# A change to a kernel

A Trainium2 kernel in Tile. Each change is traced through the code before it is run; then its result is given, and at the end why.

## The inputs

From the reference program:

~~~python
D_MODEL = 2048
BATCH = 1
SEQ = 256
DEPTH = 1
HEAD_DIM = 128
DIL_GROUPS = ((128, 1), (512, 4), (2048, 16))
HEADS_PER_DIL_GROUP = 4
N_HEADS_A = HEADS_PER_DIL_GROUP * len(DIL_GROUPS)
N_HEADS_B = 4
WIDTH_A = N_HEADS_A * HEAD_DIM
WIDTH_B = N_HEADS_B * HEAD_DIM
A_OUT = HEADS_PER_DIL_GROUP * HEAD_DIM
D_IN = 3 * WIDTH_A + 3 * WIDTH_B + 2 * D_MODEL
D_FF = 5632
CONV_WIDTH = 3
PLE_DIM = 256
BLOCK = 128
RMS_EPS = 1e-6
ALIBI_MAX = 8.0
N_Q_HEADS = 16
N_KV_HEADS = 2
HEAD_DIM_2 = 64
Q_PER_KV = N_Q_HEADS // N_KV_HEADS
WINDOW = 128
ATTN_WIDTH = N_Q_HEADS * HEAD_DIM_2
KV_WIDTH = N_KV_HEADS * HEAD_DIM_2
SSM_GROUP = 16
SSM_GROUPS = 32
SSM_WIDTH = SSM_GROUP * SSM_GROUPS
SSM_STATE = 64
DT_MIN = 0.001
DT_MAX = 0.1
IN_COLS = ATTN_WIDTH + 2 * KV_WIDTH + SSM_WIDTH + 2 * D_MODEL
NEG_BIG = -1e30
_drawn_inputs = setup_inputs
def setup_inputs(seed=0):
    out = dict(first_inputs(seed))
    for name, value in second_inputs(seed + 1).items():
        if name != "x":
            out[name + "_2"] = value
    return out
def setup_inputs(seed=0):
    import zlib
    import numpy as np
    out = dict(_drawn_inputs(seed))
    spreads = {}
    factors = {'conv_b': 6.741,
     'attn_norm_g_2': 8.0,
     'b_in_2': 8.0,
     'attn_sinks_2': 8.0,
     'ssm_a_re_2': 64.0,
     'ssm_a_im_2': 64.0,
     'ssm_log_dt_2': 64.0,
     'ssm_b_re_2': 64.0,
     'ssm_b_im_2': 64.0,
     'ssm_c_re_2': 64.0,
     'ssm_c_im_2': 64.0,
     'b_glu_2': 8.0,
     'ffn_norm_g_2': 5.733,
     'conv_b_2': 8.0,
     'final_norm_g_2': 7.775}
    for name, (base, spread) in spreads.items():
        noise = np.random.default_rng([zlib.crc32(name.encode()), seed]).standard_normal(out[name].shape)
        drawn = base * np.exp(spread * noise) if base else spread * noise
        out[name] = __import__('jax').numpy.asarray(drawn.astype(out[name].dtype))
    for name, factor in factors.items():
        out[name] = (out[name] * factor).astype(out[name].dtype)
    return out
~~~

## The kernel

This version passes the check below. Parts that the changes do not touch are left out, as marked.

~~~python
import math
from collections import deque
from contextlib import ExitStack
import numpy as np
import concourse.bass as bass
import concourse.tile as tile
from concourse import mybir
F32 = mybir.dt.float32
F32R = mybir.dt.float32r
BF16 = mybir.dt.bfloat16
I32 = mybir.dt.int32
AF = mybir.ActivationFunctionType
OP = mybir.AluOpType
AX = mybir.AxisListType
PSUM = bass.MemoryType.PSUM
D = 2048
DFF = 5632
EPS = 1e-6
BIG = 3e32
NB = DFF // 512
RAW_BUFS = 4
HL_BUFS = 4
LEAD = 3
T4_BUFS = 25
SLOW_BUDGET = 1.7
DEBT = 4.0
WARM = (4, 2, 3)
FIRST_SIZES = [1, 1, 2, 2, 2]
X_PIECES = {0: [0], 2: [1], 3: [2], 4: [3], 5: [4, 5], 6: [6, 7]}
BG_AT_ONCE = 2
def shape_constants():
    i = np.arange(128)
    d = (i[:, None] - i[None, :]).astype(np.float64)
    blocks = []
    for dil in (1, 4, 16):
        diag = np.where((d >= 0) & (d % dil == 0), d, BIG)
        off = d + 128
        off = np.where((off % dil == 0) & ((off <= 128) if dil == 1 else True), off, BIG)
        blocks += [off, diag]
    tri = (i[:, None] >= i[None, :]).astype(np.float64)
    ones = np.ones((128, 128))
    before = np.where(i[:, None] < i[None, :], 0.0, -1e30)
    neg = np.concatenate([before, np.zeros((128, 128)), before], 1)
    diag2 = np.where(d >= 0, d, BIG)
    off2 = np.where(d < 0, d + 128, BIG)
    par = np.zeros((128, 128))
    par[:, 0] = (i // 16) % 2 == 0
    par[:, 1] = (i // 16) % 2 == 1
    return np.concatenate(blocks + [tri, ones, neg, off2, diag2, np.eye(128), par], 1).astype(np.float32)
C_DIST, C_TRI, C_ONES, C_NEG, C_D2, C_ID, C_PAR = 0, 768, 896, 1024, 1408, 1664, 1792
SLOPES_1 = np.exp2(-8.0 * np.arange(1, 13, dtype=np.float32) / np.float32(12)).astype(np.float32)
SLOPES_2 = np.exp2(-8.0 * np.arange(1, 17, dtype=np.float32) / np.float32(16)).astype(np.float32)
def operand(x):
    return x[:, 0], x[:, 1], x
class Unit:
    def __init__(self, chunks, n, evac, pre=None, turned=False, mid=None, tail=0):
        self.mid, self.tail, self.kept = mid, tail, []
        self.chunks, self.n, self.evac, self.pre, self.turned = chunks, n, evac, pre, turned
        self.kh = 1024 // n if turned else 2
        self.banks = n // 128 if turned else 2
    def matmuls(self, nc, ps, ops, hi, lo, first, end, left):
        nk, n = len(ops), self.n
        if left < self.tail:
            self.kept.append((ops, hi, lo, first, end))
            for t in range(2 if end else 0):
                for x in self.kept:
# ... lines 67 to 71 left out
        if end:
            order.sort(key=lambda kt: kt[1])
        half = len(order) // 2
        self.products(nc, ps, ops, hi, lo, first, end, order[:half])
        if self.mid and end:
            self.mid(ps)
        self.products(nc, ps, ops, hi, lo, first, end, order[half:])
    def products(self, nc, ps, ops, hi, lo, first, end, order):
        nk, n = len(ops), self.n
        for k, t in order:
            xh, xl, both = ops[k]
            s = slice(t * 128, t * 128 + 128)
            start, stop = first and k == 0, end and k == nk - 1
            if self.turned:
                nc.tensor.matmul(ps[t], hi[:, k, s], both, start=start, stop=False)
                nc.tensor.matmul(ps[t][:, 0:256], lo[:, k, s], xh, start=False, stop=stop)
            else:
                o = ps[t][:, :n]
                nc.tensor.matmul(o, xl[:, s], hi[:, k, :n], start=start, stop=False)
                nc.tensor.matmul(o, xh[:, s], hi[:, k, :n], start=False, stop=False)
                nc.tensor.matmul(o, xh[:, s], lo[:, k, :n], start=False, stop=stop)
class Prog:
    def __init__(self, tc, ctx, ins, out, tap=None):
        self.tc, self.nc, self.ins, self.out = tc, tc.nc, ins, out
        self.tap = tap or (lambda *a: None)
        pool = lambda name, bufs=1, **k: ctx.enter_context(tc.tile_pool(name=name, bufs=bufs, **k))
        self.p_raw = pool("raw", RAW_BUFS)
        self.p_hl = pool("hl", HL_BUFS)
        self.p_t4 = pool("t4", T4_BUFS)
        self.p_b16 = pool("b16", 2)
        self.p_row = pool("row", 2)
        self.p_sm = pool("sm", 4)
        self.p_c = pool("const", 1)
        self.p_acc = pool("acc", 4, space=PSUM)
        self.p_tp = pool("tp", 2, space=PSUM)
        self.p_ms = pool("ms", 2, space=PSUM)
        self.items = []
        self.fg = deque()
        self.bg = deque()
        self.slow = deque()
        self.born = {}
        self.hs = 0
        self.budget = SLOW_BUDGET
        self.XT = {}
        self.n = 0
        self.pre_dma = {}
    def name(self, s):
        self.n += 1
        return f"{s}_{self.n}"
    def t4(self, shape, dt=F32, name="t"):
        return self.p_t4.tile(shape, dt, name=self.name(name), tag="t4")
    def b16(self, shape, name="b"):
        return self.p_b16.tile(shape, F32, name=self.name(name), tag="b16")
    def sm(self, shape, name="s", dt=F32, bufs=4):
        return self.p_sm.tile(shape, dt, name=self.name(name), tag=f"sm{name}", bufs=bufs)
    def const(self, shape, name, dt=F32):
        return self.p_c.tile(shape, dt, name=name)
    def tp(self, shape):
        return self.p_tp.tile(shape, F32, name=self.name("tp"), tag="tp")
    def ms(self, shape):
        return self.p_ms.tile(shape, F32, name=self.name("ms"), tag="ms")
    def advance(self, q):
        while q:
            try:
                next(q[0])
                return
            except StopIteration:
                q.popleft()
    def job(self, gen):
        self.fg.append(gen)
        self.born[gen] = self.hs
    def charge(self, cost):
        self.budget -= cost
    def stage(self, q, job):
        try:
            self.charge(next(job) or 0)
        except StopIteration:
            q.remove(job)
    def step(self, moved):
        for _ in range(2 if len(self.fg) > 2 else 1):
            if not moved and self.fg and self.born[self.fg[0]] < self.hs:
                self.stage(self.fg, self.fg[0])
        for job in list(self.bg)[:BG_AT_ONCE]:
            self.stage(self.bg, job)
        while self.slow and self.budget > 0:
            try:
                cost = next(self.slow[0])
            except StopIteration:
                self.slow.popleft()
                continue
            if not cost:
                break
            self.budget -= cost
        self.budget = min(SLOW_BUDGET, max(self.budget, -DEBT) + SLOW_BUDGET)
    def need(self, key):
        while key not in self.XT:
            if self.fg:
                self.advance(self.fg)
            else:
                assert self.bg or self.slow, f"nothing makes {key}"
                self.advance(self.bg or self.slow)
        return self.XT[key]
    def ahead(self, keys):
        moved = False
        for k in keys[self.hs:self.hs + 2]:
            if any(x not in self.XT for x in k):
                self.advance(self.fg)
                moved = True
        return moved
    def wait(self, *keys):
        while any(k not in self.XT for k in keys):
            yield
    def drain(self, q):
        while q:
            self.advance(q)
    def unit(self, w, k0, nk, n0, n, xt, evac, pre=None, sizes=None, turned=False, mid=None, tail=0):
        chunks, c = [], 0
        sizes = list(sizes or [])
        while c < nk:
            m = sizes.pop(0) if sizes else min(2048 // n if turned else 4, nk - c)
            chunks.append((w, k0 + c * 128, m, n0, n, [(xt, c + a) if isinstance(xt, str) else xt[c + a] for a in range(m)]))
            c += m
        self.items.append(Unit(chunks, n, evac, pre, turned, mid, tail))
    def call(self, fn):
        self.items.append(fn)
    def run(self, setup):
# ... lines 198 to 202 left out
        raws, his, los = {}, {}, {}
        st = dict(dma=0, half=0)
        def dma(upto):
            while st["dma"] < min(upto, len(chunks)):
                i = st["dma"]
                w, k0, m, n0, n, _ = chunks[i][2]
                if i in self.pre_dma:
                    self.pre_dma[i]()
                kc = 2 * chunks[i][0].kh
                shape = [128, kc, 2048 // kc]
                raw = self.p_raw.tile(shape, F32, name=f"raw{i}", tag="raw")
                nc.sync.dma_start(raw[:, :m, :n], w[k0:k0 + m * 128, n0:n0 + n].rearrange("(k p) n -> p k n", p=128))
                raws[i] = raw
                st["dma"] += 1
        def split(upto):
            while st["half"] < min(upto, len(halves)):
                s = st["half"]
                ci, h = halves[s]
                m, n = chunks[ci][2][2], chunks[ci][2][4]
                kh = chunks[ci][0].kh
                e = min(kh, m - h)
                hi = self.p_hl.tile([128, kh, 1024 // kh], F32R, name=f"hi{s}", tag="hi")
                lo = self.p_hl.tile([128, kh, 1024 // kh], F32R, name=f"lo{s}", tag="lo")
                raw = raws[ci][:, h:h + e, :n]
                nc.scalar.activation(hi[:, :e, :n], raw, AF.Copy)
                nc.vector.tensor_tensor(lo[:, :e, :n], raw, hi[:, :e, :n].bitcast(F32), op=OP.subtract)
                his[s], los[s] = hi, lo
                st["half"] += 1
                if h + kh >= m:
                    del raws[ci]
        dma(RAW_BUFS)
        for u in self.items:
            if not isinstance(u, Unit):
# ... lines 236 to 240 left out
            for i, c in enumerate(u.chunks):
                _, _, m, _, n, xt = c
                for h in range(0, m, u.kh):
                    ops = [self.need(x) for x in xt[h:h + u.kh]]
                    split(self.hs + 1)
                    if ps is None:
                        ps = [self.p_acc.tile([128, 512], F32, name=self.name("acc"), tag="acc")
# ... lines 248 to 253 left out
                    split(nxt)
                    dma((halves[nxt][0] if nxt < len(halves) else len(chunks)) + RAW_BUFS)
                    self.hs += 1
                    if end:
                        u.evac(ps if u.turned else [p[:, :u.n] for p in ps])
                    self.step(self.ahead(keys))
        self.drain(self.fg)
        self.drain(self.bg)
        self.drain(self.slow)
    def transpose(self, out, in_):
        n = in_.shape[0]
        self.nc.tensor.transpose(out, in_, self.ident[:n, :n])
    def cols(self, specs, ahead=2, wait=3):
        nc = self.nc
        pend = deque()
        for spec in list(specs) + [None] * ahead:
            if spec is not None:
                rows, dst = spec
                r = self.p_row.tile([128, 128], F32, name=self.name("rows"), tag="rows", bufs=3)
# ... lines 273 to 284 left out
    def row_bcast(self, vec):
        r = self.p_row.tile([128, 512], F32, name=self.name("gb"), tag="gb")
        n = vec.shape[-1]
        self.nc.gpsimd.dma_start(r[:, :n], bass.AP(tensor=vec.tensor, offset=vec.offset, ap=[[0, 128], [1, n]]))
        return r
    def split_to(self, dst, src):
        hi, lo = dst
        self.nc.scalar.activation(hi, src, AF.Copy)
        self.nc.vector.tensor_tensor(lo, src, hi.bitcast(F32), op=OP.subtract)
    def xt_job(self, name, kt0, X, gain=None, nk=4):
        nc = self.nc
        for a0 in range(0, nk, 2):
# ... lines 297 to 302 left out
            if gain is None:
                self.split_to((xt[:, :m, 0], xt[:, :m, 1]), ps[:, :m])
            else:
                for a in range(m):
                    k = kt0 + a0 + a
                    nc.scalar.activation(xt[:, a, 0], ps[:, a], AF.Copy, scale=gain[:, k:k + 1])
                for a in range(m):
                    k = kt0 + a0 + a
                    nc.vector.scalar_tensor_tensor(xt[:, a, 1], ps[:, a], gain[:, k:k + 1], xt[:, a, 0].bitcast(F32),
                                                   op0=OP.mult, op1=OP.subtract)
            for a in range(m):
                self.XT[name, kt0 + a0 + a] = operand(xt[:, a])
            yield
    def rstd_begin(self, ss):
        v = self.sm([128, 2], "v")
        self.nc.vector.tensor_reduce(v, ss[:, :, 0:3], axis=AX.X, op=OP.add)
        self.nc.vector.tensor_scalar(v, v, 0.5 / D, 0.5 * EPS, op0=OP.mult, op1=OP.add)
        return v
    def rstd(self, ss, v, name, urgent=True, cols=(0, 1)):
        nc = self.nc
        e = nc.vector if urgent else nc.gpsimd
# ... lines 324 to 326 left out
        nc.vector.scalar_tensor_tensor(v, ss[:, :, 3], 0.5 / D, v, op0=OP.mult, op1=OP.add)
        y = self.sm([128, n], "y", I32)
        e.tensor_scalar(y, v.bitcast(I32), -0.5, float(0x5F3759DF - (1 << 22) - (1 << 31)), op0=OP.mult, op1=OP.add)
        y = y.bitcast(F32)
        out = self.const([128, n], name)
        for it in range(3):
            t = self.sm([128, n], "nt")
            y2 = out if it == 2 else self.sm([128, n], "ny")
            if urgent:
                for c in [slice(c, c + 1) for c in range(n)]:
                    e.scalar_tensor_tensor(t[:, c], y[:, c], v[:, c], y[:, c], op0=OP.mult, op1=OP.mult)
                for c in [slice(c, c + 1) for c in range(n)]:
                    e.scalar_tensor_tensor(y2[:, c], t[:, c], -1.5, y[:, c], op0=OP.add, op1=OP.mult)
            else:
# ... lines 341 to 346 left out
    def square(self, ss, t, j, x):
        junk = self.p_row.tile([128, 512], BF16, name=self.name("junk"), tag="junk", bufs=1)
        self.nc.scalar.activation(junk[:, :x.shape[-1]], x, AF.Square, accum_out=ss[:, t, j:j + 1])
    def rows(self, r):
        p = self.tp([128, 2, 128])
        for t in range(2):
            self.transpose(p[:, t], r[:, t:t + 1].to_broadcast([128, 128]))
        o = self.p_row.tile([128, 2, 128], F32, name=self.name("R"), tag="gb")
        self.nc.scalar.activation(o, p, AF.Copy)
        return o.rearrange("p t n -> p (t n)")[:, None, :].to_broadcast([128, 2, 256])
    def sum_parts(self, o, ps):
        for a in range(2):
            self.nc.scalar.activation(o[:, a], ps[a][:, 256:512], AF.Copy)
        for a in range(2):
            self.nc.vector.tensor_tensor(o[:, a], o[:, a], ps[a][:, 0:256], op=OP.add)
    def evac_scaled(self, ps, rstd, name):
        o = self.t4([128, 2, 512], name=name)
        for t in range(2):
            self.nc.scalar.activation(o[:, t, :], ps[t], AF.Copy, scale=rstd[:, t:t + 1])
        return o
def first_block(P):
    nc, I = P.nc, P.ins
    w_in = I["w_in"][0]
    S = {}
    C = I["shape_consts"]
    tok = lambda ap: ap.rearrange("(t p) n -> p t n", p=128)
    def setup():
# ... lines 374 to 376 left out
        P.ident = P.const([128, 128], "ident")
        nc.sync.dma_start(P.ident, C[:, C_ID:C_ID + 128])
        def warm_up(n):
            p = P.ms([128, 512])
            for _ in range(n):
                nc.tensor.matmul(p, warm[:, 0, :128], warm[:, 1], start=True, stop=True)
        warm_up(WARM[0])
        S["x"] = P.b16([128, 2, D], "x")
        S["ss0"] = P.const([128, 2, 4], "ss0")
        P.g_mix = P.const([128, 16], "g_mix")
        r = P.p_row.tile([128, 128], F32, name=P.name("rows"), tag="rows", bufs=3)
# ... lines 388 to 390 left out
        nc.vector.tensor_copy(P.g_mix, p)
        P.job(x_job())
        warm_up(WARM[1])
        def before_first():
            P.advance(P.fg)
            warm_up(WARM[2])
        P.items.insert(0, before_first)
    def load_x(dst, n0, n):
        nc.sync.dma_start(dst[:, :, n0:n0 + n], tok(I["x"][0])[:, :, n0:n0 + n])
    def x_piece(i):
        for j in X_PIECES[i]:
            load_x(S["x"], 256 * j, 256)
    P.pre_dma = {i: (lambda i=i: x_piece(i)) for i in X_PIECES}
    def x_job():
# ... lines 405 to 407 left out
        for j in range(4):
            for t in range(2):
                P.square(S["ss0"], t, j, S["x"][:, t, j * 512:(j + 1) * 512])
            yield
        r = P.XT["rstd"] = P.rstd(S["ss0"], P.rstd_begin(S["ss0"]), "rstd0", urgent=False)
        P.XT["rstdq"] = P.const([128, 2], "rstdq")
        nc.vector.tensor_scalar(P.XT["rstdq"], r, 1.0 / math.sqrt(128.0), None, op0=OP.mult)
        yield
        S["cB"] = P.t4([128, 640], name="cB")
# ... lines 417 to 421 left out
    def columns():
        rows = lambda ap: ap.rearrange("o (r c) -> (o r) c", c=128)
        P.g_ffn = P.const([128, 16], "g_ffn")
        P.cw1 = P.const([128, 4, 88], "cw1")
        cw = I["conv_w"][0].rearrange("w (r c) -> w r c", c=128)
        specs = [(rows(I["g_ffn_pre"]), P.g_ffn)] + [(cw[w], P.cw1[:, w]) for w in range(3)]
        specs.append((rows(I["conv_b"]), P.cw1[:, 3]))
        yield from P.cols(specs + second_columns(P))
        nc.vector.tensor_scalar(P.bq, P.bq, 0.125, None, op0=OP.mult)
    def alloc_heads(key, how):
        def go():
            S[key] = how()
        return go
    def rows(q):
        if ("R", q) not in S:
            S["R", q] = P.rows(P.need("rstdq" if q else "rstd"))
        return S["R", q]
    def qk(key, n0, q, sizes=None):
        def evac(ps, i):
            o = S[key][:, 2 * i:2 * i + 2]
            P.sum_parts(o, ps)
            def job():
                nc.vector.tensor_tensor(o, o, rows(q), op=OP.mult)
                if i:
                    P.XT[key] = True
                yield
            P.job(job())
        def both(ps):
            for i in range(2):
                evac(ps[2 * i:2 * i + 2], i)
        if sizes:
            P.unit(w_in, 0, 16, n0, 512, "u", both, sizes=sizes, turned=True)
        else:
            for i in range(2):
                P.unit(w_in, 0, 16, n0 + 256 * i, 256, "u", lambda ps, i=i: evac(ps, i), turned=True)
    def vv(key, n0):
        def evac(ps):
            for t in range(2):
                nc.scalar.activation(S[key][:, t], ps[t], AF.Copy, scale=P.need("rstd")[:, t:t + 1])
            P.XT[key] = True
        P.unit(w_in, 0, 16, n0, 512, "u", evac)
    def heads4(name):
        return P.t4([128, 4, 256], name=name)
# ... lines 465 to 478 left out
        nc.scalar.activation(sp, sp, AF.Exp, scale=-1.0)
        nc.scalar.activation(sp, sp, AF.Ln, bias=1.0)
# ... lines 481 to 502 left out
    def start_stick():
        P.bg.extend(stick(h) for h in range(4))
    def dilated(s, qt):
        yield from P.wait(*[f"{c}a{g}" for g in range(3) for c in "qkv"])
        nk = 1 + qt
        n = 3 * nk * 128
        sc = P.t4([128, n], name="sc")
        qs = slice(qt * 128, (qt + 1) * 128)
# ... lines 511 to 524 left out
        nc.scalar.activation(sc, sc, AF.Exp, bias=m[:, 0:1], accum_out=m[:, 1:2])
# ... lines 526 to 529 left out
        pt = P.t4([128, n], name="pt")
# ... lines 531 to 550 left out
    P.setup = setup
    for key, n0 in (("qb", 4608), ("kb", 5120)):
        P.call(alloc_heads(key, lambda key=key: heads4(key)))
# ... lines 554 to 558 left out
    def alloc_A():
        big = [P.b16([128, 4, 1024], "qkv") for _ in range(2)]
        for i, key in enumerate(A_keys):
            buf = big[i // 4][:, i % 4] if i < 8 else P.t4([128, 1024], name=key)
            S[key] = buf.rearrange("p (h t) -> p h t", h=2 if key[0] == "v" else 4)
# ... lines 564 to 570 left out
    def gate_unit(c, j):
        def evac(ps):
            gates[c, j] = P.evac_scaled(ps, P.need("rstd"), "g" + c)
        P.unit(w_in, 0, 16, 6144 + (2048 if c == "b" else 0) + 512 * j, 512, "u", evac)
    def branch(c, j):
        def pre():
            g = gates[c, j]
            nc.scalar.activation(g, g, AF.Sigmoid)
        def evac(ps):
            g = gates[c, j]
            for t in range(2):
                nc.vector.tensor_tensor(g[:, t], g[:, t], ps[t], op=OP.mult)
            if c == "b":
                ga = gates.pop(("a", j))
                nc.vector.tensor_tensor(ga, ga, g, op=OP.add)
                gates.pop(("b", j))
                P.job(P.xt_job("mix", 4 * j, ga))
# ... lines 588 to 598 left out
    def start_out():
        S["ss1"] = P.const([128, 2, 4], "ss1")
        S["ss2"] = P.const([128, 2, 4], "ss2")
        P.h = P.b16([128, 2, D], "h")
        for j in range(4):
            load_x(P.h, 512 * j, 512)
        pe = P.t4([128, 2, 256], name="p")
        nc.gpsimd.dma_start(pe, tok(I["p"][0, 0]))
        P.job(P.xt_job("p", 0, pe, nk=2))
    def out_unit(j):
        def pre():
            S["gb", j] = P.row_bcast(I["g_mix_post"][0, 512 * j:512 * (j + 1)])
# ... lines 611 to 628 left out
        def add(i):
            if i < 8:
                f, c = fs(i // 2), slice(256 * (i % 2), 256 * (i % 2) + 256)
                for t in range(2):
                    if i >= 6:
                        nc.vector.tensor_tensor(f[:, t, c], f[:, t, c], gb[:, c], op=OP.mult)
                    hi = P.h[:, t, 256 * i:256 * i + 256]
                    nc.vector.scalar_tensor_tensor(hi, f[:, t, c], rstd[:, t:t + 1], hi, op0=OP.mult, op1=OP.add)
# ... lines 637 to 647 left out
    def norm_job(gb):
        yield from normed("h", S["rstd1"], lambda j: fgs[j], gb, P.g_ffn)
        fgs.clear()
        P.XT["rstd_f"] = P.rstd(S["ss2"], P.rstd_begin(S["ss2"]), "rstd2", urgent=False)
        yield
    P.e = {}
    def e_unit(j):
        def evac(ps):
            P.e[j] = P.t4([128, 2, 512], name="e")
            for t in range(2):
                nc.scalar.activation(P.e[j][:, t], ps[t], AF.Copy)
            P.charge(9)
        P.unit(I["w_ple_in"][0], 0, 2, 512 * j, 512, "p", evac, mid=(lambda ps: P.advance(P.fg)) if j % 2 else None)
# ... lines 661 to 665 left out
    def start_ffn():
        S["f"] = P.b16([128, 2, D], "f")
# ... lines 668 to 694 left out
    P.ss_x2 = None
    def ple_unit(j):
        def evac(ps):
# ... lines 698 to 702 left out
            for t in range(2):
                nc.scalar.activation(g[:, t], ps[t], AF.Sigmoid)
                nc.vector.tensor_tensor(g[:, t], g[:, t], e[:, t], op=OP.mult)
                nc.vector.tensor_tensor(hj[:, t], hj[:, t], g[:, t], op=OP.add)
            def job():
                yield from P.xt_job("x2", 4 * j, hj, P.g_attn)
                for t in range(2):
                    P.square(P.ss_x2, t, j, hj[:, t])
                if j == 3:
                    P.XT["rstd_x2"] = P.rstd(P.ss_x2, P.rstd_begin(P.ss_x2), "rstd4", urgent=False)
                yield
# ... lines 714 to 717 left out
def ffn(P, w_up, w_down, xt, rstd, cw, gelu, conv_value, down, last_pre, before_last=None, last_how={}):
    nc = P.nc
    R = {}
    def rows():
        if not R:
            R[0] = P.rows(rstd())
        return R[0]
    def conv(src, dst, f):
        c = cw()
        for a in range(2):
            nc.scalar.activation(dst[:, a], src[:, a], AF.Identity, scale=c[:, 2, f + a:f + a + 1],
                                 bias=c[:, 3, f + a:f + a + 1])
        for a in range(2):
            for w, sh in ((1, 1), (0, 2)):
                nc.vector.scalar_tensor_tensor(dst[:, a, sh:], src[:, a, :256 - sh], c[:, w, f + a:f + a + 1],
                                               dst[:, a, sh:], op0=OP.mult, op1=OP.add)
    def features(ps):
        o = P.t4([128, 2, 2, 256], name="up")
        P.sum_parts(o[:, 0], ps)
        return o
    G = {}
    def gate_evac(b):
        def evac(ps):
            o = features(ps)
            def job():
                src, dst = o[:, 0], o[:, 1]
                nc.vector.tensor_tensor(src, src, rows(), op=OP.mult)
                conv(src, dst, 2 * b)
                yield
                nc.scalar.activation(dst, dst, gelu)
                G[b] = dst
            P.job(job())
        return evac
    def value_evac(b):
        def evac(ps):
            o = features(ps)
            def job():
                g = G.pop(b)
                v = o[:, 0]
# ... lines 757 to 769 left out
    def ups(b):
        cols = (0, DFF) if conv_value else (DFF, 0)
        if b == 0:
            P.unit(w_up, 0, 16, cols[0], 512, xt, lambda ps: [gate_evac(i)(ps[2 * i:2 * i + 2]) for i in range(2)], turned=True)
        for i in (2 * b, 2 * b + 1):
            if b:
                P.unit(w_up, 0, 16, cols[0] + 256 * i, 256, xt, gate_evac(i), turned=True)
            P.unit(w_up, 0, 16, cols[1] + 256 * i, 256, xt, value_evac(i), turned=True)
    def downs(b0, b1):
        for j in range(4):
            P.unit(w_down, b0 * 512, 4 * (b1 - b0), 512 * j, 512,
                   [(xt + "g", 4 * b0 + k) for k in range(4 * (b1 - b0))],
                   lambda ps, j=j: down(ps, j, b0 == 0, b1 == NB),
                   (lambda j=j: last_pre(j)) if b1 == NB else None,
                   **(last_how if b1 == NB and j == 3 else {}))
# ... lines 785 to 793 left out
    if before_last:
        P.call(before_last)
    for b in (9, 10):
        ups(b)
    downs(8, 11)
def second_columns(P):
    nc, I = P.nc, P.ins
    rows = lambda ap: ap.rearrange("o (r c) -> (o r) c", c=128)
    P.g_attn = P.const([128, 16], "g_attn")
    P.g_ffn2 = P.const([128, 16], "g_ffn2")
    P.cw2 = P.const([128, 4, 44], "cw2")
    P.bq = P.const([128, 8], "bq")
    P.bu = P.const([128, 4], "bu")
    P.bk = P.const([128, 2], "bk")
    P.dskip = P.const([128, 4], "dskip")
    cw = I["conv_w_2"][0].rearrange("w (r c) -> w r c", c=128)
    b = I["b_in_2"]
    kb = b[0, 1024:1152]
    kb = bass.AP(tensor=kb.tensor, offset=kb.offset, ap=[[64, 2], [0, 2], [1, 64]])
    P.sinks = P.const([128, 16], "sinks")
    P.bv = P.const([128, 128], "bv")
    for dst, src in ((P.sinks, I["attn_sinks_2"][0]), (P.bv, b[0, 1152:1280])):
        nc.gpsimd.dma_start(dst, bass.AP(tensor=src.tensor, offset=src.offset, ap=[[0, 128], [1, src.shape[0]]]))
    return [(rows(I["attn_norm_g_2"]), P.g_attn), (rows(I["ffn_norm_g_2"]), P.g_ffn2)] + \
        [(cw[w], P.cw2[:, w]) for w in range(3)] + \
        [(rows(I["conv_b_2"]), P.cw2[:, 3]), (rows(b[:, 0:1024]), P.bq), (rows(b[:, 1280:1792]), P.bu),
         (rows(I["ssm_d_2"]), P.dskip), ((kb, lambda r: r[:2].rearrange("k (d e) -> k d e", d=2)), P.bk)]
def second_block(P):
    nc, I = P.nc, P.ins
    w_in, b_in = I["w_in_2"][0], I["b_in_2"][0]
    S = {}
    C = I["shape_consts"]
    rstd = lambda: P.need("rstd_x2")
    def ssm_params():
        w = P.t4([128, 64, 16], name="ssmw")
        n_used = [0]
        def col():
            n_used[0] += 1
            return w[:, n_used[0] - 1]
# ... lines 833 to 835 left out
        a_re, a_im, dt = col(), col(), col()
        r2 = P.sm([128, 2], "ldt")
        nc.gpsimd.dma_start(r2[:16], I["ssm_log_dt_2"][0].rearrange("(s q) -> s q", q=2))
        par = P.sm([128, 2], "par")
        nc.gpsimd.dma_start(par, C[:, C_PAR:C_PAR + 2])
        L = P.t4([128, 1024], name="Lbc")
        Lb = L[:, 0:512].rearrange("p (i s h) -> p i s h", i=2, s=16)
# ... lines 843 to 848 left out
        r = P.p_row.tile([128, 128], F32, name=P.name("rows"), tag="rows", bufs=3)
        nc.gpsimd.tensor_copy(r[:16].rearrange("s (q p) -> s q p", q=2), r2[:16, :, None].to_broadcast([16, 2, 64]))
        yield
        yield
        p = P.tp([128, 16])
        P.transpose(p, r[:16])
        nc.scalar.activation(dt, p, AF.Exp)
        yield
        mag, th, k, t = col(), col(), col(), col()
        tt(t, a_re, dt, OP.mult)
        nc.scalar.activation(mag, t, AF.Exp)
        tt(th, a_im, dt, OP.mult)
        ts(k, th, 1.0 / (2 * math.pi), 12582912.0, OP.mult, OP.add)
# ... lines 862 to 870 left out
        for a in (t, th):
            ts(a, a, pi, -pi, OP.min, OP.max)
        yield
        nc.scalar.activation(sin, th, AF.Sin)
        nc.scalar.activation(cos, t, AF.Sin)
        tab = P.t4([128, 1024], name="tab")
        PW = S["PW"] = tab[:, 0:512].rearrange("p (r i j) -> p r i j", r=2, i=16)
        AR = S["AR"] = tab[:, 512:832].rearrange("p (c l h r i) -> p c l h r i", c=2, l=5, h=2, r=2)
# ... lines 879 to 896 left out
        yield
        zb = lambda z: z[:, :, None].to_broadcast([128, 16, 16])
        BP = P.t4([128, 2, 16, 32], name="BP")
        nc.gpsimd.memset(BP, 0.0)
# ... lines 901 to 906 left out
        for q in range(2):
            ps = slice(64 * q, 64 * q + 64)
            for ri, op in ((0, OP.subtract), (1, OP.add)):
                tt(BP[ps, ri, :, 16 * q:16 * q + 16], m[ps, 2 * ri], m[ps, 2 * ri + 1], op)
        yield
        yield
        BT = S["BT"] = P.t4([128, 2, 4, 128], name="BT")
        for ri in range(2):
            p = P.ms([128, 512])
            for kt in range(4):
                P.transpose(p[:, kt * 128:(kt + 1) * 128], BP[:, ri, 4 * kt:4 * kt + 4, :].rearrange("p s h -> p (s h)"))
            nc.scalar.activation(BT[:, ri], p, AF.Copy)
            yield
        CP = P.t4([128, 2, 4, 2, 64], name="CP")
        for ri in range(2):
            for q in range(2):
                ts(CP[:, ri, :, q], Lc[:, ri], par[:, q:q + 1], 1.0 - 2.0 * ri, OP.mult, OP.mult)
        CT = S["CT"] = P.t4([128, 2, 4, 128], name="CT")
        yield
        yield
        for ri in range(2):
            p = P.ms([128, 512])
            for kt in range(4):
                P.transpose(p[:, kt * 128:(kt + 1) * 128], CP[:, ri, kt].rearrange("p q e -> p (q e)"))
            nc.scalar.activation(CT[:, ri], p, AF.Copy)
            yield
        def cmul(o, a, b, tmp):
            (orr, oi), (xr, xi), (yr, yi) = o, a, b
            tt(tmp[0], xr, yr, OP.mult)
            tt(tmp[1], xi, yi, OP.mult)
            tt(tmp[2], xr, yi, OP.mult)
            tt(tmp[3], xi, yr, OP.mult)
            tt(orr, tmp[0], tmp[1], OP.subtract)
            tt(oi, tmp[2], tmp[3], OP.add)
        for n in (1, 2, 4, 8):
            tmp = [m[:, i, :, 0:n] for i in range(4)]
            top = [PW[:, ri, :, n - 1:n].to_broadcast([128, 16, n]) for ri in range(2)]
            cmul([pw(ri, n + 1, 2 * n) for ri in range(2)], [pw(ri, 1, n) for ri in range(2)], top, tmp)
            yield
        cur = (PW[:, 0, :, 15], PW[:, 1, :, 15])
        for lev in range(5):
            src = (PW[:, 0, :, 0], PW[:, 1, :, 0]) if lev == 0 else cur
            for hf in range(2):
                s8 = slice(8 * hf, 8 * hf + 8)
                for ri in range(2):
                    nc.gpsimd.tensor_copy(AR[:, 0, lev, hf, ri], src[0][:, s8])
# ... lines 953 to 957 left out
            yield
        P.XT["ssm"] = True
        yield
    P.ssm_params = ssm_params
    def ssm():
# ... lines 963 to 966 left out
        for hf in range(2):
            X = P.b16([128, 2, 8, 16, 16], "xs")
            for i in range(8):
                kt, sub = 2 * hf + i // 4, i % 4
                rows = slice(32 * sub, 32 * sub + 32)
                p = P.ms([128, 2, 256])
                for ri in range(2):
                    nc.tensor.matmul(p[:, ri], BT[rows, ri, kt], uT[rows, kt], start=True, stop=True)
                nc.scalar.activation(X[:, :, i].rearrange("p r b j -> p r (b j)"), p, AF.Copy)
                yield
            m = P.t4([128, 1024], name="scan")
            m2 = P.t4([128, 1024], name="scan")
            def level(lev, src, dst):
                n = src.shape[-1]
                A = [AR[:, c, lev, hf, :, :, None].to_broadcast([128, 2, 8, n]) for c in range(2)]
                v = [z[:, :16 * n].rearrange("p (r i b) -> p r i b", r=2, i=8) for z in (m, m2)]
                tt(v[0], A[0], src, OP.mult)
                tt(v[1], A[1], src, OP.mult)
                yield 0.7
                tt(dst, dst, v[0], OP.add)
                for ri in range(2):
                    tt(dst[:, ri], dst[:, ri], v[1][:, 1 - ri], OP.add)
# ... lines 989 to 991 left out
            for lev in range(1, 5):
                d = 1 << (lev - 1)
                yield from level(lev, X[:, :, :, 0:16 - d, 15], X[:, :, :, d:16, 15])
                yield 0.9
            for i0 in (0, 4):
                sh = [128, 4, 15, 15]
                v = [z[:, :900].rearrange("p (i b j) -> p i b j", i=4, b=15) for z in (m, m2)]
                c = [X[:, ri, i0:i0 + 4, 0:15, 15:16].to_broadcast(sh) for ri in range(2)]
                a = [PW[:, ri, 8 * hf + i0:8 * hf + i0 + 4, None, 0:15].to_broadcast(sh) for ri in range(2)]
                x = [X[:, ri, i0:i0 + 4, 1:16, 0:15] for ri in range(2)]
                for ro, ra, rc, op in ((0, 0, 0, OP.add), (0, 1, 1, OP.subtract), (1, 0, 1, OP.add), (1, 1, 0, OP.add)):
                    z = v[ra]
# ... lines 1004 to 1009 left out
            for kt in (2 * hf, 2 * hf + 1):
                p = P.ms([128, 256])
                for sub in range(4):
                    i = 4 * (kt - 2 * hf) + sub
                    o = p[32 * sub:32 * sub + 32]
                    for ri in range(2):
                        nc.tensor.matmul(o, CT[:, ri, kt, 32 * sub:32 * sub + 32],
                                         X[:, ri, i].rearrange("p b j -> p (b j)"), start=ri == 0, stop=ri == 1)
                nc.vector.scalar_tensor_tensor(y[:, kt], uT[:, kt], P.dskip[:, kt:kt + 1], p, op0=OP.mult, op1=OP.add)
# ... lines 1019 to 1021 left out
        for k0 in (0, 2):
            t = P.t4([128, 2, 2, 256], F32R, "ys")
            P.split_to((t[:, :, 0], t[:, :, 1]), y[:, k0:k0 + 2])
            for a in range(2):
                P.XT["ys", k0 + a] = operand(t[:, a])
        yield
    def features(ps, key, dst, scale, bias):
        tk = P.evac_scaled(ps, rstd(), "tk")
        def job():
            for a0 in (0, 2):
                pt = P.tp([128, 2, 256])
                for a in range(2):
                    for t in range(2):
                        P.transpose(pt[:, a, t * 128:(t + 1) * 128], tk[:, t, (a0 + a) * 128:(a0 + a + 1) * 128])
                for a in range(2):
                    k = a0 + a
                    nc.scalar.activation(dst()[:, k], pt[:, a], AF.Identity, scale=scale, bias=bias(k))
                yield
            P.XT[key] = True
        P.job(job())
    def proj(n0, n, evac, pre=None):
        P.unit(w_in, 0, 16, n0, n, "x2", evac, pre)
    def alloc(key, shape):
        def go():
            S[key] = P.t4(shape, name=key)
        P.call(go)
    P.call(lambda: P.slow.append(ssm()))
    alloc("uT", [128, 4, 256])
    proj(1280, 512, lambda ps: features(ps, "uT", lambda: S["uT"], 1.0, lambda k: P.bu[:, k:k + 1]))
    def kv_evac(ps):
        tk = P.t4([128, 2, 2, 2, 64], name="ktok")
        for t in range(2):
            for d in range(2):
                nc.scalar.activation(tk[:, t, :, d], ps[t][:, 0:128].rearrange("p (k e) -> p k e", k=2), AF.Copy,
                                     scale=rstd()[:, t:t + 1])
            nc.vector.scalar_tensor_tensor(S["v"][:, t * 128:(t + 1) * 128], ps[t][:, 128:256], rstd()[:, t:t + 1],
                                           P.bv, op0=OP.mult, op1=OP.add)
        def job():
            pt = P.tp([128, 2, 256])
            for g in range(2):
                for t in range(2):
                    P.transpose(pt[:, g, t * 128:(t + 1) * 128], tk[:, t, g].rearrange("p d e -> p (d e)"))
            for g in range(2):
                nc.scalar.activation(S["kd"][:, g], pt[:, g], AF.Identity, bias=P.bk[:, g:g + 1])
            P.XT["kd"] = True
            yield
        P.job(job())
    def alloc_kv():
        t = P.t4([128, 1024], name="kv")
        S["v"] = t[:, 256:512]
        S["kd"] = t[:, 512:1024].rearrange("p (a n) -> p a n", a=2)
        S["d2"] = t[:, 0:256]
        nc.gpsimd.dma_start(S["d2"], C[:, C_D2:C_D2 + 256])
    P.call(alloc_kv)
    proj(1024, 256, kv_evac)
    def window(g, hq, qt):
        yield from P.wait("kd", f"q{g}")
        nk = 1 + qt
        w = nk * 128
        qs = slice(qt * 128, qt * 128 + 128)
        q, kd, v = S[f"q{g}"], S["kd"], S["v"]
        h0 = 8 * g + 4 * hq
        sc = P.t4([128, 4, w], name="sc2")
        dist = S["d2"][:, 256 - w:256]
        for par in range(2):
            p = P.ms([128, 2, w])
            half = slice(64 * par, 64 * par + 64)
            for i in range(2):
                nc.tensor.matmul(p[:, i], q[half, 2 * hq + i, qs], kd[half, g, 0:w], start=True, stop=True)
            for i in range(2):
                h = 2 * i + par
                nc.vector.scalar_tensor_tensor(sc[:, h], dist, -float(SLOPES_2[h0 + h]), p[:, i],
                                               op0=OP.mult, op1=OP.add)
            yield 0.33 * nk
        per = 4 // nk
        st = P.sm([128, 4, 4], "st")
        sink = P.sinks[:, h0:h0 + 4]
        m, l, e, r = st[:, 0], st[:, 1], st[:, 2], st[:, 3]
        nc.vector.tensor_reduce(m, sc, axis=AX.X, op=OP.max)
        nc.vector.tensor_tensor(m, m, sink, op=OP.max)
        nc.vector.tensor_tensor(e, sink, m, op=OP.subtract)
        nc.vector.tensor_scalar(m, m, -1.0, None, op0=OP.mult)
        for i in range(4):
            nc.scalar.activation(sc[:, i], sc[:, i], AF.Exp, bias=m[:, i:i + 1], accum_out=l[:, i:i + 1])
        nc.scalar.activation(e, e, AF.Exp)
        yield 0.4 + 0.55 * nk
        yield
        nc.vector.tensor_tensor(l, l, e, op=OP.add)
        nc.vector.reciprocal(r, l)
        yield 0.2
        pt = P.t4([128, 4, w], name="pt2")
        for i0 in range(0, 4, per):
            p = P.ms([128, per, w])
            for i in range(per):
                for b in range(nk):
                    P.transpose(p[:, i, b * 128:(b + 1) * 128], sc[:, i0 + i, b * 128:(b + 1) * 128])
            nc.scalar.activation(pt[:, i0:i0 + per], p, AF.Copy)
            yield
        yield
        o = P.ms([128, 4, 64])
        for i in range(4):
            for b in range(nk):
                nc.tensor.matmul(o[:, i], pt[:, i, b * 128:(b + 1) * 128], v[:, b * 128 + 64 * g:b * 128 + 64 * g + 64],
                                 start=b == 0, stop=b == nk - 1)
        ob = sc.rearrange("p a n -> p (a n)")[:, 0:256]
        nc.vector.tensor_tensor(ob.rearrange("p (a e) -> p a e", a=4), o, r[:, :, None].to_broadcast([128, 4, 64]), op=OP.mult)
        yield 0.3
        yield
        kp = 4 * g + 2 * hq
        if qt == 0:
            S["at", kp] = P.t4([128, 2, 2, 256], F32R, "at")
        at = S["at", kp]
        p = P.ms([128, 2, 128])
        for a in range(2):
            P.transpose(p[:, a], ob[:, a * 128:(a + 1) * 128])
        P.split_to((at[:, :, 0, qs], at[:, :, 1, qs]), p)
        if qt == 1:
            for a in range(2):
                P.XT["at", kp + a] = operand(at[:, a])
        yield
    for g in range(2):
        alloc(f"q{g}", [128, 4, 256])
        proj(512 * g, 512, lambda ps, g=g: features(ps, f"q{g}", lambda: S[f"q{g}"], 0.125,
                                                    lambda k: P.bq[:, 4 * g + k:4 * g + k + 1]))
        P.call(lambda g=g: P.bg.extend(window(g, hq, qt) for hq in range(2) for qt in range(2)))
    gates = {}
    def gate_unit(c, j):
        n0 = {"a": 1792, "s": 3840}[c] + 512 * j
        def pre():
            S["gb", c, j] = P.row_bcast(b_in[n0:n0 + 512])
        def evac(ps):
            gb = S.pop(("gb", c, j))
            o = gates[c, j] = P.t4([128, 2, 512], name="g" + c)
            for t in range(2):
                nc.vector.scalar_tensor_tensor(o[:, t], ps[t], rstd()[:, t:t + 1], gb, op0=OP.mult, op1=OP.add)
            P.charge(1.3)
        proj(n0, 512, evac, pre)
    def branch(c, j):
        def pre():
            g = gates[c, j]
            nc.scalar.activation(g, g, AF.Sigmoid)
        def evac(ps):
            g = gates[c, j]
            for t in range(2):
                nc.vector.tensor_tensor(g[:, t], g[:, t], ps[t], op=OP.mult)
            if c == "s":
                ga = gates.pop(("a", j))
                nc.vector.tensor_tensor(ga, ga, g, op=OP.add)
                gates.pop((c, j))
                P.job(P.xt_job("mg", 4 * j, ga))
        w, nk, xt = {"a": (I["w_branch_attn_2"][0], 8, "at"), "s": (I["w_branch_ssm_2"][0], 4, "sg")}[c]
        P.unit(w, 0, nk, 512 * j, 512, xt, evac, pre)
    def glu_unit(i):
        def evac(ps):
            gb = S["bglu"][:, 512 * i:512 * i + 512]
            o = P.t4([128, 2, 512], name="glu")
            for t in range(2):
                nc.vector.tensor_tensor(o[:, t], ps[t], gb, op=OP.add)
            if i == 0:
                S["glu"] = o
            else:
                nc.scalar.activation(o, o, AF.Sigmoid)
                nc.vector.tensor_tensor(S["glu"], S["glu"], o, op=OP.mult)
                P.job(P.xt_job("sg", 0, S.pop("glu")))
        P.unit(I["w_glu_2"][0], 0, 4, 512 * i, 512, "ys", evac)
    def load_bglu():
        S["bglu"] = P.t4([128, 1024], name="bglu")
        v = I["b_glu_2"][0]
        nc.gpsimd.dma_start(S["bglu"], bass.AP(tensor=v.tensor, offset=v.offset, ap=[[0, 128], [1, 1024]]))
    for c in "as":
        for j in range(4):
            gate_unit(c, j)
    P.call(load_bglu)
    for j in range(4):
        if j == 3:
# ... lines 1197 to 1202 left out
    def out_unit(j):
        def evac(ps):
# ... lines 1205 to 1207 left out
            for t in range(2):
                nc.vector.tensor_tensor(hj[:, t], hj[:, t], ps[t], op=OP.add)
            def job():
                yield from P.xt_job("hx", 4 * j, hj, P.g_ffn2)
                for t in range(2):
                    P.square(S["ss"], t, j, hj[:, t])
                if j == 3:
                    P.XT["rstd_hx"] = P.rstd(S["ss"], P.rstd_begin(S["ss"]), "rstd5", urgent=False)
                yield
            P.job(job())
        P.unit(I["w_out_2"][0], 0, 16, 512 * j, 512, "mg", evac)
    for j in range(4):
# ... lines 1220 to 1237 left out
    def final(ps, t):
# ... lines 1239 to 1242 left out
        for j in (0, 1, 3, 2):
            hj = h[:, j * 512:(j + 1) * 512]
            if j in (1, 2):
                nc.scalar.activation(hj, hj, AF.Copy, scale=r)
            elif j == 0:
                nc.vector.tensor_scalar(hj, hj, r, None, op0=OP.mult)
            else:
                nc.vector.scalar_tensor_tensor(hj, hj, r, S["gb", "final", 3], op0=OP.mult, op1=OP.mult)
# ... lines 1251 to 1254 left out
def two_pi_parts():
    rest, parts = 2 * math.pi, []
    for bits in (11, 11, 11):
        e = math.floor(math.log2(rest))
        q = 2.0 ** (e - bits + 1)
        p = math.floor(rest / q) * q
        parts.append(p)
        rest -= p
    return parts + [float(np.float32(rest))]
_INS = ['x', 'p', 'g_mix_pre', 'w_in', 'w_branch_a', 'w_branch_b', 'w_out', 'g_mix_post', 'g_ffn_pre', 'w_up',
        'conv_w', 'conv_b', 'w_down', 'g_ffn_post', 'w_ple_in', 'w_ple_gate', 'attn_norm_g_2', 'w_in_2', 'b_in_2',
# ... lines 1266 to 1268 left out
def body(tc, ins, out):
    with ExitStack() as ctx:
        P = Prog(tc, ctx, ins, out)
        ctx.enter_context(tc.manual_schedule())
        first_block(P)
        second_block(P)
        P.run(P.setup)
def kernel(**inputs):
# ... lines 1277 to 1282 left out
    for name, a in data.items():
        arrays[f"in_{name}_dram"] = a
        ins[name] = nc.dram_tensor(f"in_{name}_dram", a.shape, mybir.dt.from_np(a.dtype), kind="ExternalInput").ap()
    out = nc.dram_tensor("out_0_dram", (1, 256, D), F32, kind="ExternalOutput").ap()
# ... lines 1287 to 1291 left out
~~~

## The check

Each version is built for the chip and then run in the instruction-level simulator with its race detector on. The run must end, and the outputs must be finite and agree with the reference within bounds. A version can fail by a data race, a semaphore race, a deadlock, NaN or inf, wrong values, a read of memory that it has not written, or a refusal by the build. The simulator fills memory that was never written with NaN and refuses most reads of bytes that still belong to an earlier tile. Tile gives a tile its slot at its first write; tiles of one tag take their slots in the order in which the code first writes them, while other ready work may be reordered; a deadlock over slots is found when the kernel is built.

## Change 1, to the kernel above

~~~diff
--- before.py
+++ after.py
@@ -112,6 +112,7 @@
         self.born = {}
         self.hs = 0
         self.budget = SLOW_BUDGET
+        self.at_once = BG_AT_ONCE
         self.XT = {}
         self.n = 0
         self.pre_dma = {}
@@ -151,7 +152,7 @@
         for _ in range(2 if len(self.fg) > 2 else 1):
             if not moved and self.fg and self.born[self.fg[0]] < self.hs:
                 self.stage(self.fg, self.fg[0])
-        for job in list(self.bg)[:BG_AT_ONCE]:
+        for job in list(self.bg)[:self.at_once]:
             self.stage(self.bg, job)
         while self.slow and self.budget > 0:
             try:
@@ -1073,77 +1074,87 @@
         S["d2"] = t[:, 0:256]
         nc.gpsimd.dma_start(S["d2"], C[:, C_D2:C_D2 + 256])
     P.call(alloc_kv)
+    P.call(lambda: setattr(P, "at_once", 1))
     proj(1024, 256, kv_evac)
-    def window(g, hq, qt):
+    def window(g, qt):
         yield from P.wait("kd", f"q{g}")
         nk = 1 + qt
         w = nk * 128
         qs = slice(qt * 128, qt * 128 + 128)
         q, kd, v = S[f"q{g}"], S["kd"], S["v"]
-        h0 = 8 * g + 4 * hq
-        sc = P.t4([128, 4, w], name="sc2")
+        sc = [P.t4([128, 4, w], name="sc2") for _ in range(2)]
         dist = S["d2"][:, 256 - w:256]
-        for par in range(2):
-            p = P.ms([128, 2, w])
-            half = slice(64 * par, 64 * par + 64)
+        for turn in range(2):
+            p = [P.ms([128, 2, w]) for _ in range(2)]
             for i in range(2):
-                nc.tensor.matmul(p[:, i], q[half, 2 * hq + i, qs], kd[half, g, 0:w], start=True, stop=True)
+                for hq in range(2):
+                    par = (hq + turn) % 2
+                    half = slice(64 * par, 64 * par + 64)
+                    nc.tensor.matmul(p[hq][:, i], q[half, 2 * hq + i, qs], kd[half, g, 0:w], start=True, stop=True)
             for i in range(2):
-                h = 2 * i + par
-                nc.vector.scalar_tensor_tensor(sc[:, h], dist, -float(SLOPES_2[h0 + h]), p[:, i],
-                                               op0=OP.mult, op1=OP.add)
-            yield 0.33 * nk
-        per = 4 // nk
-        st = P.sm([128, 4, 4], "st")
-        sink = P.sinks[:, h0:h0 + 4]
+                for hq in range(2):
+                    h = 2 * i + (hq + turn) % 2
+                    nc.vector.scalar_tensor_tensor(sc[hq][:, h], dist, -float(SLOPES_2[8 * g + 4 * hq + h]), p[hq][:, i],
+                                                   op0=OP.mult, op1=OP.add)
+            yield 0.66 * nk
+        st = P.sm([128, 4, 8], "st", bufs=2)
+        sink = P.sinks[:, 8 * g:8 * g + 8]
         m, l, e, r = st[:, 0], st[:, 1], st[:, 2], st[:, 3]
-        nc.vector.tensor_reduce(m, sc, axis=AX.X, op=OP.max)
+        nc.vector.tensor_reduce(m[:, 0:4], sc[0], axis=AX.X, op=OP.max)
+        yield 0.55 * nk
+        nc.vector.tensor_reduce(m[:, 4:8], sc[1], axis=AX.X, op=OP.max)
         nc.vector.tensor_tensor(m, m, sink, op=OP.max)
         nc.vector.tensor_tensor(e, sink, m, op=OP.subtract)
         nc.vector.tensor_scalar(m, m, -1.0, None, op0=OP.mult)
-        for i in range(4):
-            nc.scalar.activation(sc[:, i], sc[:, i], AF.Exp, bias=m[:, i:i + 1], accum_out=l[:, i:i + 1])
+        for hq in range(2):
+            for h in range(4):
+                i = 4 * hq + h
+                nc.scalar.activation(sc[hq][:, h], sc[hq][:, h], AF.Exp, bias=m[:, i:i + 1], accum_out=l[:, i:i + 1])
         nc.scalar.activation(e, e, AF.Exp)
-        yield 0.4 + 0.55 * nk
+        yield 0.5 + 0.55 * nk
         yield
         nc.vector.tensor_tensor(l, l, e, op=OP.add)
         nc.vector.reciprocal(r, l)
-        yield 0.2
-        pt = P.t4([128, 4, w], name="pt2")
+        per = 4 // nk
+        pt = [P.t4([128, 4, w], name="pt2") for _ in range(2)]
         for i0 in range(0, 4, per):
-            p = P.ms([128, per, w])
-            for i in range(per):
+            for hq in range(2):
+                p = P.ms([128, per, w])
+                for i in range(per):
+                    for b in range(nk):
+                        P.transpose(p[:, i, b * 128:(b + 1) * 128], sc[hq][:, i0 + i, b * 128:(b + 1) * 128])
+                nc.scalar.activation(pt[hq][:, i0:i0 + per], p, AF.Copy)
+            yield
+        yield
+        ob = [s.rearrange("p a n -> p (a n)")[:, 0:256] for s in sc]
+        for hq in range(2):
+            o = P.ms([128, 4, 64])
+            for i in range(4):
                 for b in range(nk):
-                    P.transpose(p[:, i, b * 128:(b + 1) * 128], sc[:, i0 + i, b * 128:(b + 1) * 128])
-            nc.scalar.activation(pt[:, i0:i0 + per], p, AF.Copy)
-            yield
-        yield
-        o = P.ms([128, 4, 64])
-        for i in range(4):
-            for b in range(nk):
-                nc.tensor.matmul(o[:, i], pt[:, i, b * 128:(b + 1) * 128], v[:, b * 128 + 64 * g:b * 128 + 64 * g + 64],
-                                 start=b == 0, stop=b == nk - 1)
-        ob = sc.rearrange("p a n -> p (a n)")[:, 0:256]
-        nc.vector.tensor_tensor(ob.rearrange("p (a e) -> p a e", a=4), o, r[:, :, None].to_broadcast([128, 4, 64]), op=OP.mult)
-        yield 0.3
-        yield
-        kp = 4 * g + 2 * hq
-        if qt == 0:
-            S["at", kp] = P.t4([128, 2, 2, 256], F32R, "at")
-        at = S["at", kp]
-        p = P.ms([128, 2, 128])
-        for a in range(2):
-            P.transpose(p[:, a], ob[:, a * 128:(a + 1) * 128])
-        P.split_to((at[:, :, 0, qs], at[:, :, 1, qs]), p)
-        if qt == 1:
+                    nc.tensor.matmul(o[:, i], pt[hq][:, i, b * 128:(b + 1) * 128],
+                                     v[:, b * 128 + 64 * g:b * 128 + 64 * g + 64], start=b == 0, stop=b == nk - 1)
+            nc.vector.tensor_tensor(ob[hq].rearrange("p (a e) -> p a e", a=4), o,
+                                    r[:, 4 * hq:4 * hq + 4, None].to_broadcast([128, 4, 64]), op=OP.mult)
+        yield 0.8
+        yield
+        for hq in range(2):
+            kp = 4 * g + 2 * hq
+            if qt == 0:
+                S["at", kp] = P.t4([128, 2, 2, 256], F32R, "at")
+            at = S["at", kp]
+            p = P.ms([128, 2, 128])
             for a in range(2):
-                P.XT["at", kp + a] = operand(at[:, a])
-        yield
+                P.transpose(p[:, a], ob[hq][:, a * 128:(a + 1) * 128])
+            P.split_to((at[:, :, 0, qs], at[:, :, 1, qs]), p)
+            if qt == 1:
+                for a in range(2):
+                    P.XT["at", kp + a] = operand(at[:, a])
+        yield 0.8
     for g in range(2):
         alloc(f"q{g}", [128, 4, 256])
         proj(512 * g, 512, lambda ps, g=g: features(ps, f"q{g}", lambda: S[f"q{g}"], 0.125,
                                                     lambda k: P.bq[:, 4 * g + k:4 * g + k + 1]))
-        P.call(lambda g=g: P.bg.extend(window(g, hq, qt) for hq in range(2) for qt in range(2)))
+        P.call(lambda g=g: P.bg.extend([window(g, 0), window(g, 1)]))
     gates = {}
     def gate_unit(c, j):
         n0 = {"a": 1792, "s": 3840}[c] + 512 * j
~~~

### Trace

1. The hunks in order.
 - `Prog.__init__` gains `self.at_once = BG_AT_ONCE` (2).
 - `step` slices `self.bg` with `self.at_once`.
 - A `P.call` placed after `alloc_kv` sets `at_once` to 1.
 - `window(g, hq, qt)` becomes `window(g, qt)` and handles both values of `hq`. It takes two `sc2`, two `pt2`, two `ms` tiles per turn, one `st` of `[128, 4, 8]` with `bufs=2`, and two `at` tiles at `qt == 0`.
 - The launch becomes `P.bg.extend([window(g, 0), window(g, 1)])`.

2. Job order. `S["at", kp]` is made only when `qt == 0`, at the end of `window(g, 0)`, and read by `window(g, 1)`. Could the second run first? The setattr call stands in `items` before the units of `kv`, `q0` and `q1`, and the extend call comes after each `q` unit. From then on `list(self.bg)[:1]` stages only the head. `need` goes through `advance`, which also takes `q[0]`, and so does `drain`. So `window(g, 0)` is exhausted before `window(g, 1)` starts, and g=0 before g=1.

3. Can a head job block for ever with one job at a time? The head waits on `kd` and `q{g}`, which fg jobs set. `need` advances fg first. Jobs left in bg from earlier code would be advanced first. Whether one of those waits on a job behind it lies in lines left out. No window produces a key that anything ahead of it in bg is shown to want.

4. Score indices. Turn 0: hq=0 has par 0, hq=1 has par 1. Turn 1 swaps them. For hq=1, turn=0, i=1: the operand is `q[64:128, 3, qs]`, which is head 8g + 2*3 + 1 = 8g+7. The consumer has h = 2+1 = 3 and slope index 8g+4+3 = 8g+7. They agree. Turn 1, hq=1, i=0: par 0, head 8g+4; h=0, slope 8g+4. Over both turns each `sc[hq]` receives h in {0,2} and {1,3}, so all four rows are written before the reduce.

5. PSUM in the score part. A matmul on partitions 0..63 now stands beside one on 64..127, which are different row tiles. The Trainium skill's PSUM page warns that two row tiles must not write one bank and quadrant together. Do they share a bank here? p[0] and p[1] are separate tiles of `ms`, each padded to a bank. For w=256, `[128, 2, 256]` in fp32 is exactly 2048 B. Within one turn `par` depends on hq and turn only, so both i of one bank use the same row half. In turn 1 the bank may be written from the other half, but only after the vector reads have released the old tile, and those reads follow the earlier matmuls. No same-bank pair of row tiles is in flight.

6. Flags. Each score matmul has `start=True, stop=True` on its own columns. The i=1 start clears the bank's bits but leaves i=0's finished data. In the `o` part, group i completes b=0, b=1 before group i+1 starts; with nk=2 no group is open when another clears.

7. `ms` slots. There are two. A turn needs both: the first writes are i=0,hq=0 then i=0,hq=1, the order of the tile() calls. All reads of both stand before the yield, so no pair is held across a yield. The printed ssm parts also take and evacuate `ms` within one segment. The transposes and `o` use one tile per hq, each read before the next is taken. No cycle arises here.

8. Statistics. `st[:, 0]` is `[128, 8]`. The reduces write m[:, 0:4] and m[:, 4:8]. Sinks `8g:8g+8` cover both halves in head order. After negation, `bias=m[:, i:i + 1]` with i=4hq+h fits, and `l` columns 0..7 are all filled by `accum_out`. `e` is exponentiated, then `l + e` and the reciprocal fill `r` 0..7. `r[:, 4*hq:4*hq+4, None]` broadcasts to `[128,4,64]`. Nothing is unwritten.
 Space: old 4 x 64 B, new 2 x 128 B, both 256 B before padding. Only one window is alive, so two slots suffice. Another user of the tag `smst` would have to be in lines left out; none is printed.

9. The removed `yield 0.2` after the reciprocal only shifts emission. The transposes read `sc`, whose Exp writes come earlier, and Tile orders that dependence. The Vector operands are legal: each score op and each `o` product has one PSUM input.

10. Probabilities and reuse of `sc`. For nk=1, per=4: one i0, one transposing round for each hq. For nk=2, per=2: i0 = 0 and 2, two blocks each, filling `[128, 2, 256]` = 2 KiB. `pt[0]` is first written before `pt[1]`, the call order. `ob[hq]` overlays the first 256 elements of `sc[hq]` (512 or 1024 long), and is written only after every transpose of that tile. Value columns reach 128+64+63 = 255 of `v`'s 256.

11. Output. kp = 4g and 4g+2, each with a=0,1: operands 4g..4g+3, eight for `branch("a")`. They are registered at qt=1, when both `qs` halves have been written. `ob[hq]` columns a*128 hold two heads in order, matching the old kp layout.

12. Slots of `t4`, 25 of them. Before, two windows in flight held two `sc2` and two `pt2`; now one window holds the same four. Is anything held longer? Yes: the second `at` is first written at the end of `window(g, 0)`, where before it came with the third window. For about eleven steps one more tile is alive.
 Steps per g: qt=0 has 2+1+1+1+1+1+1+1+1 = 10 yields, qt=1 has 11, plus ends: 23. Before, it was about 23 too, two at once. Charges: before 2.42nk + 1.8 per pair, now 2.42nk + 2.1. Pace is nearly equal.

13. Is that extra tile one too many? Around g=0, qt=1: x2 operands probably 8 (the allocation in xt_job is left out), kv, q0, q1 = 11; ssm `tab`, `BT`, `CT`, `uT`, two `scan`, perhaps `y` = 18; sc/pt 4 = 22; at 2 = 24; first gate = 25. It fits, narrowly. During g=1 there are more gates and `at` tiles, but `q0` is gone, and how far ssm has got depends on left-out cost yields. The total cannot be formed from the printed lines, so no overflow is established; it remains the main risk.

14. Weighing. Order, heads, banks, statistics and aliasing all close. The riskiest new access is the pair of different row-half matmuls side by side, closed by `p = [P.ms([128, 2, w]) for _ in range(2)]` with `par = (hq + turn) % 2` fixed per bank. If a failure comes, it would be a slot deadlock in `t4` at build. The forecast is a pass.

Verdict before the run: it passes the check (chance of passing: 77 in 100).

### Result

The version deadlocked.

~~~text
DeadlockException: Deadlock detected!
Tile gb_758_14185 (needed by I-14186, InstDMACopy from kernel.py::289) is waiting for a slot of tag 'gb' of pool 'row' (bufs=2); all of that tag's slots are held by gb_733_13769, gb_754_14002.
Tile pt2_738_13814 (needed by I-13826, InstActivation from kernel.py::1126) is waiting for a slot of tag 't4' of pool 't4' (bufs=25); all of that tag's slots are held by BT_510_10407, CT_514_10468, at_669_12984, at_671_12990, at_715_13600, at_717_13606, ga_679_13096, ga_692_13314, ga_709_13529, ga_732_13753, kv_622_12251, pt2_737_13813, sc2_721_13666, sc2_722_13667, tab_503_10278, uT_605_12061, x2_581_11579, x2_583_11605, x2_590_11748, x2_592_11774, x2_599_11917, x2_601_11943, x2_609_12087, x2_611_12113, y_627_12321.
Tile raw297_13847 (needed by I-13848, InstDMACopy from kernel.py::215) is waiting for a slot of tag 'raw' of pool 'raw' (bufs=4); all of that tag's slots are held by raw293_13598, raw294_13664, raw295_13729, raw296_13789.
Tile ms_742_13849 (needed by I-13850, InstMatmult from kernel.py::266) is waiting for a slot of tag 'ms' of pool 'ms' (bufs=2); all of that tag's slots are held by ms_740_13821, ms_741_13827.
If the tiles on a line above must be live at the same time, raise bufs= for their tag or give some of them another tag.
  line 1298, in kernel: with tile.TileContext(nc) as tc:
~~~

## Trying a fix

The `t4` line is the root. `pt2_738` needs a 26th slot; its 25 holders are eight `x2`, four `ga`, four `at`, `kv`, `tab`, `BT`, `CT`, `uT`, `y`, two `sc2` and `pt2_737`. This is `window(1, 1)`: `window(1, 0)` has already written `at_715` and `at_717`, where the old order had only one of that pair beside two `sc2` and two `pt2`. The `x2` tiles wait for later gate units, whose own `t4` tiles come behind `pt2_738`. The `sc2` pair waits for this window's end. The list `pt = [P.t4([128, 4, w], name="pt2") for _ in range(2)]` makes the excess. A repair must give the window one tile less and ask for nothing after it; one `pt` reused by both `hq` does both. A second `pt2` taken late could fall behind the ssm's `scan` tiles.

~~~diff
--- before.py
+++ after.py
@@ -1117,23 +1117,23 @@
         nc.vector.reciprocal(r, l)
         per = 4 // nk
-        pt = [P.t4([128, 4, w], name="pt2") for _ in range(2)]
-        for i0 in range(0, 4, per):
-            for hq in range(2):
+        pt = P.t4([128, 4, w], name="pt2")
+        ob = [s.rearrange("p a n -> p (a n)")[:, 0:256] for s in sc]
+        for hq in range(2):
+            for i0 in range(0, 4, per):
                 p = P.ms([128, per, w])
                 for i in range(per):
                     for b in range(nk):
                         P.transpose(p[:, i, b * 128:(b + 1) * 128], sc[hq][:, i0 + i, b * 128:(b + 1) * 128])
-                nc.scalar.activation(pt[hq][:, i0:i0 + per], p, AF.Copy)
+                nc.scalar.activation(pt[:, i0:i0 + per], p, AF.Copy)
             yield
-        yield
-        ob = [s.rearrange("p a n -> p (a n)")[:, 0:256] for s in sc]
-        for hq in range(2):
             o = P.ms([128, 4, 64])
             for i in range(4):
                 for b in range(nk):
-                    nc.tensor.matmul(o[:, i], pt[hq][:, i, b * 128:(b + 1) * 128],
+                    nc.tensor.matmul(o[:, i], pt[:, i, b * 128:(b + 1) * 128],
                                      v[:, b * 128 + 64 * g:b * 128 + 64 * g + 64], start=b == 0, stop=b == nk - 1)
             nc.vector.tensor_tensor(ob[hq].rearrange("p (a e) -> p a e", a=4), o,
                                     r[:, 4 * hq:4 * hq + 4, None].to_broadcast([128, 4, 64]), op=OP.mult)
+            if hq < nk - 1:
+                yield
         yield 0.8
         yield
~~~

The peak named in the message becomes exactly 25, and the window then finishes without another `t4` slot, freeing two `sc2`, `pt` and `kv`. Copies for `hq=1` wait for the `hq=0` products on `pt`, which stand earlier on TensorE, so no cycle forms. Yield counts stay 10 and 11. The remaining risk is that the `scan` tiles or the later gates meet the same full pool, since the charges differ slightly from the passing version. A pass is likely. Chance of passing: 80 in 100.

The patched version passed the check.

The run confirms that one `t4` tile fewer per window closes the deadlock; the patched version was not run on a chip. It does not test the guess that a second `pt2` taken late could fall behind the `scan` tiles. The sentence that a repair "must give the window one tile less" is too strict: as the message says, more slots or another tag, where there is room, would also answer it. The patch cures the fault and keeps the paired score matmuls. It gives up the interleaving of the two `hq` in the transposes, because the `hq=1` copies into `pt` wait for the `hq=0` products.

## Why change 1 failed

The rule, from the check and the message, is that a tile gets its slot at its first write and waits while all `bufs` slots of its tag are held; the wait never ends if every release depends on work that stands behind it. Before the change the order of the jobs protected these lines: the windows of `hq=0` were under way first, so the second `at` of a group was not yet written while the two `hq=1` windows took their `sc2` and `pt2` tiles.

On a chip. The build stops while the instructions are being ordered, so no program exists and nothing reaches a chip.

The trace in hindsight. Step 12 found the mechanism, "one more tile is alive", but step 13 counted only "g=0, qt=1". It then dismissed g=1 with "there are more gates and `at` tiles, but `q0` is gone" and made no sum. One could be formed from the `x2`, `kv`, `tab`, `BT`, `CT`, `uT`, `y`, `sc2` and `pt2` tiles that step 13 itself used, although the allocations of `x2` and `y` are left out, plus four `at` and the four `ga` gates: it comes to 26, one past the tag's slots, with no `scan` tile and without `q0` and `q1`. How far ssm and the gates had got was uncertain, but a g=0 sum already at 25 of 25 made that a reason for doubt, not for a pass.

Step 3 asked whether jobs wait on keys. It never asked whether a window could wait on a slot whose release stands behind it in program order. Steps 4 to 11 hold: the patched version passed with the score lines, their `ms` tiles, the statistics and the output lines as the change wrote them. Step 14 called the row-half matmuls the riskiest access, named this deadlock as the likely form of a failure, and still forecast a pass.

To carry over. When jobs are merged or serialised over a tag that is nearly full, count its live tiles at each trip, the last one included, with every output tile of earlier jobs that is still to be read, and where the count passes the slots, check whether some holder's last reader can run without the tile that must wait.
